# A change to a kernel

A Trainium2 kernel in raw Bass. Each change is traced through the code before it is run; then its result is given, and at the end why.

## The inputs

From the reference program:

~~~python
D_MODEL = 1024
BATCH = 1
SEQ = 512
DEPTH = 2
N_MIXERS = 3
HEAD_DIM = 64
DIFF_HEADS = D_MODEL // (2 * HEAD_DIM)
ATTN_QBLOCK = 128
DIL_HEADS = D_MODEL // HEAD_DIM
DIL_PATTERNS = ((128, 1), (512, 4), (2048, 16))
DIL_QBLOCK = 64
RWKV_HEADS = D_MODEL // HEAD_DIM
DECAY_LORA = 64
AAA_LORA = 64
GATE_LORA = 128
MEM_LEN = 256
XATT_HEADS = 4
D_FF = 2816
CONV_WIDTH = 3
ALPHA = (2 * DEPTH) ** 0.25
BETA = (8 * DEPTH) ** -0.25
LN_EPS = 1e-5
GN_EPS = 64e-5
NEG_INF = -1e30
N_A = len(range(0, DEPTH, N_MIXERS))
N_B = len(range(1, DEPTH, N_MIXERS))
N_C = len(range(2, DEPTH, N_MIXERS))
DEPTH_2 = 1
CHUNK = 64
GLA_HEADS = 4
GLA_DK = 64
GLA_DV = 128
GLA_GATE_RANK = 16
GLA_TAU = 16.0
ATT_HEADS = 8
ATT_DH = 64
IDX_HEADS = 8
IDX_DH = 32
TOPK_MAX = 256
Q_BLOCK = CHUNK
REL_BUCKETS = 32
REL_MAX_DIST = 128
N_GROUPS = 4
EXPERTS_PER_GROUP = 8
N_EXPERTS = N_GROUPS * EXPERTS_PER_GROUP
EXPERT_TOPK = 2
D_EXPERT = 128
EPS = 1e-6
GLA_QK_W = GLA_HEADS * GLA_DK
def setup_inputs(seed=0):
    out = dict(first_inputs(seed))
    for name, value in second_inputs(seed + 1).items():
        if name != "x":
            out[name + "_2"] = value
    return out
def setup_inputs(seed=0):
    import zlib
    import numpy as np
    out = dict(_drawn_inputs(seed))
    spreads = {}
    factors = {'diff_lambda': 5.7,
     'diff_subln': 3.174,
     'ffn_conv_b': 3.189,
     'g_gla_2': 10.674,
     'g_q_2': 8.0,
     'g_k_2': 8.0,
     'b_rg_2': 26.809,
     'b_re_2': 17.576,
     'rel_bias_2': 4.168,
     'g_ffn_2': 2.86}
    for name, (base, spread) in spreads.items():
        noise = np.random.default_rng([zlib.crc32(name.encode()), seed]).standard_normal(out[name].shape)
        drawn = base * np.exp(spread * noise) if base else spread * noise
        out[name] = jnp.asarray(drawn.astype(out[name].dtype))
    for name, factor in factors.items():
        out[name] = (out[name] * factor).astype(out[name].dtype)
    return out
~~~

## The kernel

This version passes the check below. Parts that the changes do not touch are left out, as marked.

~~~python
import math
from contextlib import ExitStack
import numpy as np
import concourse.bass as bass
from concourse import mybir
F32 = mybir.dt.float32
F32R = mybir.dt.float32r
I32 = mybir.dt.int32
ALU = mybir.AluOpType
ACT = mybir.ActivationFunctionType
AX_X = mybir.AxisListType.X
P = 128
T = 512
TT = T // P
# ... lines 15 to 19 left out
UC = 256
# ... lines 21 to 35 left out
DIFF_SLOPES = [2.0 ** -(h + 1) for h in range(DIFF_H)]
SLOPES = [2.0 ** (-8.0 * (h + 1) / DIL_H) for h in range(DIL_H)]
# ... lines 38 to 42 left out
class Lin:
    def __init__(self, base, step=0, reg=None):
        self.base, self.step, self.reg = base, step, reg
    def __add__(self, k):
        return Lin(self.base + k, self.step, self.reg)
    def __mul__(self, k):
        return Lin(self.base * k, self.step * k, self.reg)
    def half(self):
        assert self.step % 2 == 0
        return Lin(self.base // 2, self.step // 2, self.reg)
    @property
    def v(self):
        return self.base if self.reg is None or self.step == 0 else self.reg * self.step + self.base
    def at(self):
        return slice(self.base, self.base + 1) if self.reg is None or self.step == 0 else bass.ds(self.v, 1)
# ... lines 58 to 94 left out
def program(nc, a, out):
    with ExitStack() as ctx:
        base = (nc.sbuf_base + 31) // 32 * 32
        def at(name, kb, shape, dt=F32):
            return nc.alloc_sbuf_tensor_at(name, shape, dt, offset=base + int(kb * 1024))
# ... lines 100 to 102 left out
        xh = at("xh", 16, [P, KC, T], F32R)
        xl = at("xl", 32, [P, KC, T], F32R)
# ... lines 105 to 120 left out
        A0 = 146
# ... lines 122 to 150 left out
        x_e = [at(f"x_e{n}", kb, [P, 4 * M]) for n, kb in enumerate((A0, A0 + 4, 106, 110))]
        f_c = at("f_c", A0, [P, 2, T])
        f_g = at("f_g", A0 + 4, [P, 2, T])
        f_y = at("f_y", A0 + 24, [P, 2, T])
        i_q = at("i_q", A0, [P, 2, T])
        i_k = at("i_k", A0 + 4, [P, T])
        i_mask_of = at("i_mask_of", A0 + 9, [P, TT * (TT + 1) // 2 * P])
        s_k = at("s_k", A0 + 14, [P, TT, T])
        s_q = at("s_q", A0 + 22, [P, TT, T])
        q_n4 = at("q_n4", A0 + 38, [P, 2, TT, T])
        s_v = at("s_v", A0 + 30, [P, TT, T])
        g_q = at("g_q", A0 + 38, [P, 2, T])
        g_k = at("g_k", A0 + 42, [P, TT, UC])
        g_v = at("g_v", A0 + 46, [P, TT, T])
        g_r = at("g_r", A0 + 30, [P, TT, T])
        g_a = at("g_a", 138, [P, TT, UC])
        g_d = at("g_d", 200, [P, TT, UC])
        g_dec = at("g_dec", 204, [P, 2, 8])
        walpha = at("walpha", 205, [P, UC])
        sm_t = at("sm_t", A0 + 14, [P, T])
        e_z = at("e_z", A0, [P, KC, T])
        e_tok = at("e_tok", A0 + 16, [P, TT, D])
        rt_t = at("rt_t", 110, [36, T])
        route = at("route", 112, [P, ROUTE])
        m_lg = at("m_lg", A0 + 48, [P, TT, 36])
        m_rb = at("m_rb", A0 + 48.75, [P, 36])
        m_tmp = at("m_tmp", A0 + 49, [P, TT, GROUPS, PER_GROUP])
        m_e = at("m_e", A0 + 49.5, [P, 5, TT, PER_GROUP])
        m_g = at("m_g", A0 + 50.25, [P, 16, TT])
# ... lines 180 to 213 left out
        i_r = at("i_r", 142, [P, 2, T])
        ps = ctx.enter_context(nc.psum_tensor("ps", [P, 8, T], F32))
# ... lines 216 to 243 left out
        U_QI, U_SM, U_QA, U_KA, U_VA, U_RA, U_QB, U_KB, U_VB, U_GA, U_GB, U_BR, U_OUT, U_RT = (
# ... lines 245 to 249 left out
        drained = [sem("drained0"), sem("drained1")]
# ... lines 251 to 270 left out
        sm_done, wi_tr, wi_s, i_qk, i_relu, i_acc, i_cut, i_mask, i_edge = (
            sem(n) for n in ("sm_done", "wi_tr", "wi_s", "i_qk", "i_relu", "i_acc", "i_cut",
# ... lines 273 to 286 left out
        e_hi, e_lo, e_done, e_xtr, e_xhi, e_xlo, e_silu, e_prod, e_htr, e_hhi, e_hlo = (
            sem("e_" + n) for n in ("hi", "lo", "done", "xtr", "xhi", "xlo", "silu", "prod", "htr", "hhi", "hlo"))
# ... lines 289 to 295 left out
        def dil_units(pg, j):
# ... lines 297 to 301 left out
            group = pg // 2 + 1
            if pg % 2 == 0:
                return [(Lin(U_ATT[1] + first), None, 0, group)]
            return [(Lin(U_ATT[1] + first + k), None, k + 1, group) for k in range(2)]
# ... lines 306 to 365 left out
        def emptied(eng, u):
            eng.wait_ge(drained[slot_of(u)], (u.half() * 2 + 2).v)
# ... lines 368 to 383 left out
        def _(sp):
# ... lines 385 to 419 left out
            def next_values_out(half):
                for k in range(2):
                    emptied(sp, Lin(U_NEXT_MV[2 * half + k]))
# ... lines 423 to 454 left out
            def dil_load(u, pg, p, group):
                if group is None:
                    pair(u, lqkv, 3 * p * D + pg * P, (3 * p + 1) * D + pg * P)
                else:
                    square(u, lqkv, (3 * p + 2) * D + group * UC)
            for n, unit in enumerate(dil_first()):
                dil_load(*unit)
# ... lines 462 to 470 left out
            for pg, j in DIL_STEPS:
                for unit in dil_units(pg, j):
                    dil_load(*unit)
# ... lines 474 to 477 left out
            load(Lin(U_SM), (lambda s: raw[:, s, :, 0:40], w3[:, :, C_KI:C_KI + 40]),
                 (lambda s: raw[:, s, :, 64:80], w3[:, :, C_AL:C_AL + 16]))
            square(Lin(U_QA), w_in, C_QA)
# ... lines 481 to 484 left out
            square(Lin(U_KA), w_in, C_KA)
# ... lines 486 to 494 left out
            for n, (u, col) in enumerate(((U_QB, C_QB), (U_KB, C_KB), (U_VB, C_VB))):
# ... lines 496 to 525 left out
            def expert_weights(v, group):
                kind, g, half = EXPERT_UNITS[v]
                m, first = v % RAWS, group * PER_GROUP + g % PAIRS * 2
# ... lines 529 to 640 left out
        def _(act):
            def high(u, n=UC):
                s = slot_of(u)
                if u.step == 0 and u.base >= UNITS:
                    return
                act.wait_ge(raw_in[s], (u.half() * 32 + 32).v)
                if u.base >= 2:
                    act.wait_ge(chunk_done, (u * 2 + -2).v)
                act.activation(wh[:, s, 0:4, 0:n], raw[:, s, 0:4, 0:n], ACT.Copy).then_inc(hi_done, 1)
                act.activation(wh[:, s, 4:8, 0:n], raw[:, s, 4:8, 0:n], ACT.Copy).then_inc(hi_done, 1)
            def bank(j):
                return ps[:, j]
            def done(u, j):
                act.wait_ge(chunk_done, (u * 2 + (j + 1)).v)
            def copy_half(u, j, dst, func=ACT.Copy, scale=1.0):
                done(u, j)
                act.activation(dst(j), bank(j), func, scale=scale).then_inc(drained[slot_of(u)], 1)
            def copy_out(u, dst, func=ACT.Copy, scale=1.0):
                copy_half(u, 0, dst, func, scale)
                high(u + 2)
                copy_half(u, 1, dst, func, scale)
# ... lines 662 to 664 left out
            for c in range(KC):
                act.wait_ge(rows_landed[c // 2], 16)
                act.activation(xh[:, c], X[:, c], ACT.Copy).then_inc(xh_ready, 1)
                if c == 1:
                    high(Lin(0))
            high(Lin(1))
# ... lines 671 to 673 left out
            act.activation(subln8, par[:, 0, R_SUBLN:R_SUBLN + 1], ACT.Copy, scale=1 - LAMBDA_INIT)
# ... lines 675 to 680 left out
            def diff_store(u, role, j):
                g = u.base // 3
                copy_half(u, j, lambda j: (d_q, d_k)[role][:, g % 2, j],
                          scale=1.0 if role else 1 / DIFF_SLOPES[2 * g + j])
            def diff_exp(n):
# ... lines 686 to 689 left out
                for c in range(2):
                    act.activation((d_e, d_e1)[c][:, n % 3], d_t[:, b, c], ACT.Exp, bias=negm[:, b, c:c + 1],
                                   scale=0.125 * DIFF_SLOPES[h], accum_out=sums[:, b, c:c + 1]).then_inc(d_exp, 1)
# ... lines 693 to 699 left out
            def diff_head(h, stage):
# ... lines 701 to 708 left out
                elif stage == 1:
# ... lines 710 to 712 left out
                    act.activation(ps[:, 3], mean[:], ACT.Exp, scale=-0.5).then_inc(d_ln, 1)
                else:
                    act.wait_ge(d_on, h + 1)
                    act.activation(ps[:, 3], t2[:, 0], ACT.Copy, scale=subln8).then_inc(d_z, 1)
                    act.wait_ge(d_z, h + 1)
                    act.activation(ah[:, h], ps[:, 3], ACT.Copy).then_inc(ah_ready, 1)
            def diff_step(n):
                if n < DIFF_ITEMS:
                    diff_exp(n)
                    for u, role, q in diff_units(n):
                        if q == 1 and role < 2:
                            diff_store(u, role, 0)
                        if q == 3:
                            done(u, 1)
                            high(u + 2)
# ... lines 728 to 735 left out
            for u in range(3):
                if u < 2:
                    diff_store(Lin(u), u, 0)
                done(Lin(u), 1)
                high(Lin(u + 2))
# ... lines 741 to 747 left out
            def dil_project(u, pg, p, group):
                if group is None:
                    copy_half(u, 0, lambda j: l_q[:, pg % 2, p], scale=inv_slope[:, pg:pg + 1])
                    done(u, 1)
                    high(u + 2)
                    copy_half(u, 1, lambda j: l_k[:, pg % 2, p])
                else:
                    done(u, 1)
                    high(u + 2)
            def dil_exp(n, hd):
                m = n % 2
                act.wait_ge(l_negm, 2 * n + hd + 1)
                act.activation(l_e(n, hd), l_e(n, hd), ACT.Exp, bias=negm[:, hd, m:m + 1],
                               scale=0.125 * SLOPES[2 * (n // TT) + hd], accum_out=sums[:, hd, m:m + 1]
# ... lines 762 to 770 left out
            def dil_step(n, units):
# ... lines 772 to 785 left out
                for k, (u, pg, p, group) in enumerate(units):
                    if k == 0 and group is None:
                        copy_half(u, 0, lambda j: l_q[:, pg % 2, p], scale=inv_slope[:, pg:pg + 1])
                    if k == 0 and n >= 2:
                        dil_copy(n - 2, 2)
                    done(u, 1)
                    high(u + 2)
                    if group is None:
                        copy_half(u, 1, lambda j: l_k[:, pg % 2, p])
                if not units:
                    dil_copy(n - 2, 2)
            def next_values_high(half):
                def after(k):
                    u = Lin(U_NEXT_MV[2 * half + k])
                    done(u, 1)
                    high(u + 2)
                return after
            def norm(n, g_row, b_row=None, keep=False, memory=None, values=None):
# ... lines 804 to 818 left out
                act.activation(ps[:, RSTD], rstd[:], ACT.Exp, scale=-0.5).then_inc(ln_act, 1)
                for c in range(KC):
# ... lines 821 to 828 left out
                    if b_row is None:
                        act.activation(z, t2[:, c % 2], ACT.Copy, scale=par[:, 0, g_row + c:g_row + c + 1]
                                       ).then_inc(z_ready, 1)
                    else:
                        act.activation(by_class, as_u_j(t2[:, c % 2]), ACT.Identity,
                                       scale=par[:, 0, g_row + c:g_row + c + 1],
# ... lines 835 to 840 left out
                    else:
                        act.activation(xh[:, c], z, ACT.Copy).then_inc(xh_ready, 1)
# ... lines 843 to 847 left out
            def square_one(u, k, n, j):
                c = k * 2 + j
                act.wait_ge(drained[slot_of(u)], (u.half() * 2 + (j + 1)).v)
                act.wait_ge(acc_q_done, (c + KC * min(n, 6)).v)
                act.activation(t2[:, j:j + 1], X[:, c.at(), :], ACT.Square).then_inc(sq_done, 1)
            def residual(u0, n, early=None):
                def body(u, k):
                    square_one(u, k, n, 0)
                    done(u, 1)
                    high(u + 2)
# ... lines 858 to 863 left out
                done(Lin(u0 + 3), 1)
                high(Lin(u0 + 5))
            def skip(u, k):
                done(u, 1)
                high(u + 2)
# ... lines 869 to 873 left out
            def after_attention(layer):
                n0 = n = 3 * layer
                u0 = U_WO[layer]
                for k in range(2):
                    square_one(Lin(u0 + k), Lin(k), n, 0)
                    done(Lin(u0 + k), 1)
                    high(Lin(u0 + k + 2))
# ... lines 881 to 883 left out
                done(Lin(u0 + 2), 1)
                high(Lin(u0 + 4))
                square_one(Lin(u0 + 2), Lin(2), n, 1)
                squares(Lin(u0 + 3), Lin(3), n)
                done(Lin(u0 + 3), 1)
                high(Lin(u0 + 5))
                u0 = U_MEM[layer]
                def memory_unit(k):
                    u = Lin(u0 + k)
                    done(u, 0)
                    act.activation(x_k[:, 2 * k], bank(0)[:, 0:M], ACT.Copy).then_inc(drained[slot_of(u)], 1)
                    done(u, 1)
                    high(u + 2)
                    act.activation(x_k[:, 2 * k + 1], bank(1)[:, 0:M], ACT.Copy).then_inc(drained[slot_of(u)], 1)
                norm(n, R_LNG + 8 * n, R_LNB + 8 * n, memory=memory_unit)
                def queries(u, k):
                    for j in range(2):
                        done(u, j)
                        if j == 1:
                            high(u + 2)
                        act.activation(x_q[:, (k * 2 + j).at(), :], ps[:, j:j + 1],
                                       ACT.Copy).then_inc(drained[slot_of(u)], 1)
                over(act, U_MQ[layer], 4, queries)
                def cross_exp(i):
                    act.wait_ge(x_negm, TT * layer + i + 1)
                    for h in range(4):
                        at_ = 2048 + 1024 * (i % 2) + h * M
                        act.activation(x_e[i][:, h * M:(h + 1) * M], flat[:, at_:at_ + M], ACT.Exp,
                                       bias=negm[:, i % 2, h:h + 1], scale=1 / 16,
# ... lines 913 to 918 left out
                def values_out(k):
                    if layer == 0:
                        done(Lin(U_MV + k), 1)
                        high(Lin(U_MV + k + 2))
# ... lines 923 to 938 left out
                for part, width in enumerate(HIDDEN_PARTS):
                    def hidden(u, k):
# ... lines 941 to 943 left out
                        done(u, 0)
                        act.activation(f_c[:, b], bank(0), ACT.Identity, scale=w1, bias=bias).then_inc(f_cd, 1)
                        act.wait_ge(drained[s], (u.half() * 2 + 1).v)
                        act.activation(f_g[:, b], f_c[:, b], ACT.Gelu).then_inc(f_gd, 1)
                        done(u, 1)
                        high(u + 2)
                        act.wait_ge(drained[s], (u.half() * 2 + 2).v)
# ... lines 951 to 963 left out
            for unit in dil_first():
                dil_project(*unit)
# ... lines 966 to 969 left out
                    dil_copy(n, turn)
            dil_high(KC - 1)
            after_attention(1)
            norm(6, R_GMIX)
            def unit(u, dst, func=ACT.Copy, scale=1.0):
                copy_out(Lin(u), dst, func, scale)
            def pairs_of(x):
                return lambda j: x[:, 2 * j:2 * j + 2, :].rearrange("p t n -> p (t n)")
            unit(U_QI, lambda j: i_q[:, j])
            s = U_SM % 2
            done(Lin(U_SM), 0)
            act.activation(sm_t[0:80, :], ps[0:80, 0, :], ACT.Copy).then_inc(sm_done, 1)
            done(Lin(U_SM), 1)
            high(Lin(U_SM + 2))
            act.activation(i_k[:], ps[:, 1], ACT.Copy).then_inc(drained[s], 1)
            act.sem_inc(drained[s], 1)
# ... lines 986 to 1000 stand in the diff
                    done(u, j)
                    if j == 1:
                        high(u + 2)
                    act.activation(g_v[:, 2 * j:2 * j + 2, k * UC:(k + 1) * UC],
                                   bank(j).rearrange("p (t n) -> p t n", t=2), ACT.Copy
                                   ).then_inc(drained[slot_of(u)], 1)
            for k in range(2):
                unit(U_RA + k, lambda j: g_r[:, 2 * k + j], ACT.Silu)
            exp_and_ln()
            for j in range(2):
                act.wait_ge(g_mm, j + 1)
                act.activation(pairs_of(g_d)(j), ps[:, 4 + j], ACT.Abs).then_inc(g_abs, 1)
            for j in range(2):
                act.wait_ge(g_abs, 1 + j)
                act.activation(pairs_of(g_d)(j), pairs_of(g_d)(j), ACT.Exp, scale=-1.0).then_inc(g_abs, 1)
            for j in range(2):
# ... lines 1017 to 1030 stand in the diff
                    act.wait_ge(g_ll, h - 1)
                act.activation(zz[:, h % 2], ps[:, 4 + h], ACT.Copy).then_inc(g_sq, 1)
                act.activation(t2[:, h % 2], ps[:, 4 + h], ACT.Square).then_inc(g_sq, 1)
            def gla_rstd(h):
                act.wait_ge(g_st_mm, h + 1)
                if h >= 1:
                    act.wait_ge(g_ln, 2 * h)
                act.activation(mean[:], ps[:, 4 + h], ACT.Ln, bias=eps_rms).then_inc(g_ln, 1)
                act.wait_ge(g_ln, 2 * h + 1)
                if h >= 1:
                    act.wait_ge(g_n, h)
                act.activation(rstd[:], mean[:], ACT.Exp, scale=-0.5).then_inc(g_ln, 1)
            def gla_high(h):
                act.wait_ge(g_y, h + 1)
                act.activation(gh[:, h], zz[:, h % 2], ACT.Copy).then_inc(g_hh, 1)
            gla_squares(0)
            gla_squares(1)
            act.wait_ge(g_o, TT)
# ... lines 1049 to 1057 stand in the diff
            def shared_values(k, j):
                u = Lin(U_VB + k)
                done(u, j)
# ... lines 1061 to 1077 stand in the diff
                shared_values(1, j)
            act.wait_ge(q_mm, 8)
            for n in (1, 0):
                act.activation(q_n4[:, n], ps[:, 4 - 4 * n:8 - 4 * n], ACT.Ln, bias=eps_rms).then_inc(q_ln, 1)
            for n in range(2):
                act.wait_ge(q_ln, 2 - n)
                act.activation(q_n4[:, n], q_n4[:, n], ACT.Exp, scale=-0.5).then_inc(q_ln, 1)
            def shared_exp(n, hd):
                w, m = P * (n % TT + 1), n % 2
                act.wait_ge(s_negm, 2 * n + hd + 1)
                act.activation(s_e(n, hd)[:, 0:w], s_e(n, hd)[:, 0:w], ACT.Exp, bias=negm[:, hd, m:m + 1], scale=0.125,
# ... lines 1089 to 1095 left out
            def gate_raw(u, k, j):
                done(u, j)
                if j == 1:
                    high(u + 2)
# ... lines 1100 to 1102 left out
                act.activation(dst, bank(j), ACT.Copy).then_inc(drained[slot_of(u)], 1)
            def gate(u, k, halves=range(2)):
                for j in halves:
                    done(u, j)
                    if j == 1:
                        high(u + 2, P if u.base + 2 >= U_BR else UC)
                    act.activation(gate_b[:, 2 * k + j], bank(j), ACT.Sigmoid).then_inc(drained[slot_of(u)], 1)
# ... lines 1110 to 1125 left out
            def gate_late(k):
                for j in range(2):
                    act.wait_ge(drained[(U_GA + k) % 2], (U_GA + k) // 2 * 2 + j + 1)
# ... lines 1129 to 1135 left out
            def branch(u, k, n=P):
                done(u, 1)
                high(u + 2, n)
                act.wait_ge(b_sum, (k + 1).v)
                act.activation(xh[:, k.at(), :], zz[:, k.base % 2:k.base % 2 + 1, :], ACT.Copy).then_inc(xh_ready, 1)
# ... lines 1141 to 1153 left out
            done(Lin(U_RT), 0)
# ... lines 1155 to 1200 left out
        def _(dve):
            def bank(j):
                return ps[:, j]
            def done(u, j):
                dve.wait_ge(chunk_done, (u * 2 + (j + 1)).v)
# ... lines 1206 to 1210 left out
            for c in range(KC):
                dve.wait_ge(xh_ready, c + 1)
                dve.tensor_tensor(xl[:, c], X[:, c], xh[:, c].bitcast(F32), ALU.subtract).then_inc(xl_ready, 1)
# ... lines 1214 to 1224 left out
            def diff_values(u, j):
                done(u, j)
                dve.tensor_copy(d_v[:, u.base // 3 % 2, 2 * j:2 * j + 2, :], bank(j).rearrange("p (t n) -> p t n", t=2)
                                ).then_inc(drained[slot_of(u)], 1)
# ... lines 1229 to 1275 left out
            def dil_values(u, p, group):
                for j in range(2):
                    done(u, j)
                    dve.tensor_copy(l_v[:, group % 2, p, 2 * j:2 * j + 2, :], bank(j).rearrange("p (t n) -> p t n", t=2)
                                    ).then_inc(drained[slot_of(u)], 1)
# ... lines 1281 to 1304 left out
            def dil_step(n, units):
# ... lines 1306 to 1312 left out
                for u, pg, p, group in units:
                    if group is not None:
                        dil_values(u, p, group)
# ... lines 1316 to 1319 left out
            def scale_input(c, r):
                x_hi, x_lo, out = xh[:, c.at(), :].bitcast(F32), xl[:, c.at(), :].bitcast(F32), X[:, c.at(), :]
# ... lines 1322 to 1327 left out
            def update(u, k, r=None, n=None):
# ... lines 1329 to 1332 left out
                for j in range(2):
# ... lines 1334 to 1337 left out
                    done(u, j)
                    if r == 3:
                        dve.tensor_tensor(by_class(xc), by_class(xc), classes(psum), ALU.add).then_inc(drained[s], 1)
                    else:
                        dve.tensor_tensor(xc, xc, psum, ALU.add).then_inc(drained[s], 1)
                    if n is not None and c.base < KC - 1:
                        last = c.base == KC - 2
                        if n < 6:
                            own(drained[s], u.half() * 2 + (j + 1))
# ... lines 1347 to 1356 left out
            def next_values_copy(half):
                def after(k):
# ... lines 1359 to 1361 left out
                    for j in range(2):
                        done(u, j)
                        dve.tensor_copy(next_v[:, j, k, :], bank(j)[:, 0:UC]).then_inc(drained[slot_of(u)], 1)
                return after
            def norm(n, rms=False, keep=False, values=None):
# ... lines 1367 to 1379 left out
                for c in range(KC + 1):
# ... lines 1381 to 1391 left out
                    if e >= 0 and not keep:
                        dve.wait_ge(xh_ready, KC * event + e + 1)
                        dve.tensor_tensor(xl[:, e], e_z[:, e] if n == 7 else ps[:, 2 + e % 2], xh[:, e].bitcast(F32),
                                          ALU.subtract).then_inc(xl_ready, 1)
            def after_attention(layer):
# ... lines 1397 to 1409 left out
                def cross_values(k):
# ... lines 1411 to 1413 left out
                    for j in range(2):
                        done(u, j)
                        dve.tensor_copy(x_v[:, j, k * UC:(k + 1) * UC], bank(j)[:, 0:UC]
                                        ).then_inc(drained[slot_of(u)], 1)
# ... lines 1418 to 1455 left out
                for part, width in enumerate(HIDDEN_PARTS):
                    def hidden(u, k):
# ... lines 1458 to 1462 left out
                        dve.scalar_tensor_tensor(out=f_c[:, b, 1:T], in0=bank(0)[:, 0:T - 1], scalar=w0,
                                                 in1=f_c[:, b, 1:T], op0=ALU.mult, op1=ALU.add).then_inc(f_left, 1)
                        own(f_left, F + 1)
                        dve.scalar_tensor_tensor(out=f_c[:, b, 0:T - 1], in0=bank(0)[:, 1:T], scalar=w2,
                                                 in1=f_c[:, b, 0:T - 1], op0=ALU.mult, op1=ALU.add
                                                 ).then_inc(drained[s], 1)
                        done(u, 1)
                        dve.wait_ge(f_gd, (F + 1).v)
                        dve.tensor_tensor(f_y[:, b], f_g[:, b], bank(1), ALU.mult).then_inc(drained[s], 1)
# ... lines 1472 to 1482 left out
            for u, pg, p, group in dil_first():
                if group is not None:
                    dil_values(u, p, group)
# ... lines 1486 to 1497 left out
            for m in range(8 * (TT - 1)):
                i, h = m // 8 + 1, m % 8
                w = P * (i + 1)
                dve.wait_ge(i_relu, m + 1)
                if h == 0:
                    dve.tensor_scalar(i_m(i, 0, w), i_r[:, m % 2, 0:w], wi_row[:, i, h:h + 1], None, ALU.mult
                                      ).then_inc(i_acc, 1)
                else:
                    own(i_acc, m)
                    dve.scalar_tensor_tensor(out=i_m(i, 0, w), in0=i_r[:, m % 2, 0:w], scalar=wi_row[:, i, h:h + 1],
                                             in1=i_m(i, 0, w), op0=ALU.mult, op1=ALU.add).then_inc(i_acc, 1)
                if h == 7:
                    own(i_acc, m + 1)
# ... lines 1511 to 1531 left out
            for j in range(2):
                dve.wait_ge(g_ex, j + 1)
                half = slice(2 * j, 2 * j + 2)
                dve.tensor_tensor(g_d[:, half, :], g_d[:, half, :], g_k[:, half, :], ALU.mult).then_inc(g_kd, 1)
# ... lines 1536 to 1547 left out
            def gla_scale(h):
# ... lines 1549 to 1552 left out
                dve.scalar_tensor_tensor(out=z, in0=z, scalar=par[:, 0, R_GGLA:R_GGLA + 1], in1=g_r[:, h],
# ... lines 1554 to 1562 left out
            for n in range(8):
                if n % 4 == 0:
                    dve.wait_ge(q_ln, 3 + n // 4)
                x, row = ((s_q, R_GQ), (s_k, R_GK))[n // 4]
# ... lines 1567 to 1596 left out
            def branch(u, k):
# ... lines 1598 to 1600 left out
                for j in range(2):
                    done(u, j)
                    dve.tensor_tensor(t2[:, j:j + 1], (gate_a, gate_b)[j][:, k.at(), :],
                                      ps[:, j:j + 1], ALU.mult).then_inc(drained[s], 1)
                own(drained[s], u.half() * 2 + 2)
                dve.tensor_tensor(zz[:, b], t2[:, 0], t2[:, 1], ALU.add).then_inc(b_sum, 1)
                dve.wait_ge(xh_ready, (k + (KC * MIXED + 1)).v)
                dve.tensor_tensor(xl[:, k.at(), :], zz[:, b:b + 1], xh[:, k.at(), :].bitcast(F32), ALU.subtract
# ... lines 1609 to 1621 left out
            done(Lin(U_RT), 1)
            dve.tensor_tensor(m_lg[:], bank(1)[:, 0:TT * 36].rearrange("p (t n) -> p t n", t=TT),
                              m_rb[:].unsqueeze(1).to_broadcast([P, TT, 36]), ALU.add).then_inc(drained[U_RT % 2], 1)
            own(drained[U_RT % 2], U_RT + 1)
            dve.sem_inc(drained[U_RT % 2], 1)
# ... lines 1627 to 1733 left out
            def sorted_low(tile, half):
                dve.wait_ge(e_xhi, 2 * tile + half + 1)
                c = slice(4 * half, 4 * half + 4)
# ... lines 1737 to 1751 left out
            def hidden_low(g):
                two = slice(g % PAIRS * 2, g % PAIRS * 2 + 2)
# ... lines 1754 to 1783 left out
        def _(pe):
            def begin(u):
                pe.wait_ge(lo_done, (u + 1).v)
                return slot_of(u)
            def free(u, j):
                if u.base >= 1:
                    before = u + -1
                    pe.wait_ge(drained[slot_of(before)], (before.half() * 2 + (j + 1)).v)
# ... lines 1792 to 1797 left out
            def columns(u, hi, lo, kcs=KC, width=T, ready=None, count=2):
                s = begin(u)
                def product(j, kc):
                    cols = slice(j * P, (j + 1) * P)
                    if kc == 0:
                        free(u, j)
                    mm = triple(ps[:, j, 0:width], wh[:, s, kc, cols], wl[:, s, kc, cols],
                                hi[:, kc], lo[:, kc], kc == 0, kc == kcs - 1)
                    if kc == kcs - 1:
                        mm.then_inc(chunk_done, 1)
                if ready:
                    for kc in range(kcs):
                        ready(kc)
                        for j in range(count):
                            product(j, kc)
                else:
                    for j in range(count):
                        for kc in range(kcs):
                            product(j, kc)
            def rows(u, hi, lo, tiles=TT, bank=0):
                s = begin(u)
                for t in range(tiles):
                    rows_of(u, s, t, hi, lo, TT // tiles, bank)
            def rows_of(u, s, t, hi, lo, halves=1, bank=0):
                j, side = (t // 2, t % 2) if halves == 1 else (t, 0)
                last = side == 2 - halves
                if side == 0 and bank == 0:
                    free(u, j)
                for kc in range(KC):
                    mm = triple(ps[:, bank + j, side * UC:(side + 1) * UC],
                                hi[:, kc, t * P:(t + 1) * P], lo[:, kc, t * P:(t + 1) * P], wh[:, s, kc], wl[:, s, kc],
                                kc == 0, kc == KC - 1)
                if last:
                    mm.then_inc(chunk_done, 1)
            def quarter(u, group, q):
                s = slot_of(u)
                if q == 0:
                    begin(u)
                if group is not None:
                    rows_of(u, s, q, xh, xl)
                    return
                j = q // 2
                cols = slice(j * P, (j + 1) * P)
                if q % 2 == 0:
                    free(u, j)
                for kc in range(4 * (q % 2), 4 * (q % 2) + 4):
                    mm = triple(ps[:, j], wh[:, s, kc, cols], wl[:, s, kc, cols], xh[:, kc], xl[:, kc],
                                kc == 0, kc == KC - 1)
                if q % 2:
                    mm.then_inc(chunk_done, 1)
            def split_ready(event):
                return lambda kc: pe.wait_ge(xl_ready, KC * event + kc + 1)
            def diff_scores(n):
                h, i, par_ = n // TT, n % TT, n // 8 % 2
                if n % 8 == 0:
                    emptied(pe, Lin(3 * (n // 8)))
                    emptied(pe, Lin(3 * (n // 8) + 1))
                if n >= 1:
                    pe.wait_ge(d_scored, 2 * n)
                for c in range(2):
                    half = slice(64 * c, 64 * c + 64)
# ... lines 1859 to 1867 left out
            def diff_head(h, stage):
                if stage == 0:
                    if h % 2 == 0:
                        emptied(pe, Lin(3 * (h // 2) + 2))
# ... lines 1872 to 1883 left out
            def diff_step(n):
                if n < DIFF_ITEMS:
                    diff_scores(n)
                    for u, role, q in diff_units(n):
                        quarter(u, 0 if role == 2 else None, q)
# ... lines 1889 to 1893 left out
            def differential(ready):
                columns(Lin(0), xh, xl, ready=ready)
                columns(Lin(1), xh, xl)
                rows(Lin(2), xh, xl)
# ... lines 1898 to 1904 left out
            def dil_scores(n):
                j, par_ = n % TT, n // TT % 2
                cols = slice(j * P, (j + 1) * P)
                if n >= 1:
                    pe.wait_ge(l_scored, 4 * n)
                for hd in range(2):
                    part = slice(64 * hd, 64 * hd + 64)
                    pe.matmul(ps[:, 4 + hd], l_q[part, par_, 0, cols], l_k[part, par_, 0, :], start=True, stop=True)
                for p in (1, 2):
                    for hd in range(2):
                        part = slice(64 * hd, 64 * hd + 64)
# ... lines 1916 to 1919 left out
            def dil_flip(n, turn):
                if turn < 2:
                    pe.wait_ge(l_mix, 2 * n + turn + 1)
                if n == DIL_TAIL and turn == 1:
                    emptied(pe, Lin(U_WO[1] - 1))
                    emptied(pe, Lin(U_WO[1] - 2))
# ... lines 1926 to 1933 left out
            def dil_mix(n):
                pg, j = n // TT, n % TT
                group = pg // 2 % 2
# ... lines 1937 to 1939 left out
                for k in range(6):
                    for hd in range(2):
                        cols = slice(64 * (2 * (pg % 2) + hd), 64 * (2 * (pg % 2) + hd) + 64)
                        value = l_v[:, group, 0, k, cols] if k < TT else l_v[:, group, k - 3, j, cols]
# ... lines 1944 to 1948 left out
            def dil_step(n, units):
                dil_scores(n)
                for q in range(TT):
                    if units:
                        u, _, _, group = units[0]
                        quarter(u, group, q)
                    if n >= 2 and q < 3:
                        dil_flip(n - 2, q)
                for u, _, _, group in units[1:]:
                    for q in range(TT):
                        quarter(u, group, q)
                if n >= 2:
                    dil_mix(n - 2)
            def dilated(ready):
                for unit, (u, _, _, group) in enumerate(dil_first()):
                    if group is None:
                        columns(u, xh, xl, ready=ready if unit == 0 else None)
                    else:
                        rows(u, xh, xl)
                emptied(pe, u + -1)
                emptied(pe, u)
# ... lines 1970 to 1975 left out
            def stats(n):
# ... lines 1977 to 1981 left out
                pe.wait_ge(drained[last % 2], last // 2 * 2 + 2)
# ... lines 1983 to 1985 left out
            def next_value_rows(half):
                for k in range(2):
                    rows(Lin(U_NEXT_MV[2 * half + k]), mh, ml, tiles=2)
            def after_attention(layer):
# ... lines 1990 to 1992 left out
                columns(Lin(u0), ah, al, ready=lambda kc: pe.wait_ge(got, kc + 1))
                columns(Lin(u0 + 1), ah, al)
                columns(Lin(u0 + 2), ah, al)
                columns(Lin(u0 + 3), ah, al)
                pe.wait_ge(ml_done, 4 * (layer + 1))
                stats(n0)
                for k in range(4):
                    columns(Lin(U_MEM[layer] + k), mh, ml, width=M)
                first = split_ready(n0 + 1)
                over(pe, U_MQ[layer], 4, lambda u, k: columns(u, xh, xl, ready=first if k.base == 0 else None))
                emptied(pe, Lin(U_MQ[layer] + 2))
                emptied(pe, Lin(U_MQ[layer] + 3))
# ... lines 2005 to 2018 left out
                def values(k):
                    if layer == 0:
                        rows(Lin(U_MV + k), mh, ml, tiles=2)
# ... lines 2022 to 2030 left out
                if layer == 0:
                    emptied(pe, Lin(U_MV + 2))
# ... lines 2033 to 2040 left out
                for c in range(KC):
                    if c >= 4:
                        pe.wait_ge(x_al, KC * layer + c - 3)
                    if c == 6 and layer == 0:
                        emptied(pe, Lin(U_MV + 3))
# ... lines 2046 to 2049 left out
                over(pe, U_MO[layer], 4, lambda u, k: columns(
# ... lines 2051 to 2055 left out
                for part, width in enumerate(HIDDEN_PARTS):
                    first = split_ready(n0 + 2) if part == 0 else None
                    over(pe, u0, width, lambda u, k: columns(u, xh, xl, ready=first if k.base == 0 else None))
                    over(pe, u0 + width, 4, lambda u, k: columns(
# ... lines 2060 to 2073 left out
                pe.matmul(ps[:, SQUARE], mean_d, t2[:, 1], start=False, stop=True).then_inc(stat_mm, 1)
            for c in range(KC):
                pe.wait_ge(sq_done, KC * 6 + c + 1)
                pe.matmul(ps[:, 5], mean_d, zz[:, c % 2], start=c == 0, stop=c == KC - 1
                          ).then_inc(keep_mm, 1)
            columns(Lin(U_QI), xh, xl, ready=split_ready(6))
            columns(Lin(U_SM), xh, xl, count=1)
            pe.wait_ge(sm_done, 1)
            free(Lin(U_SM), 1)
            pe.matmul(ps[:, 1], rep32[0:32, :], sm_t[0:32, :], start=True, stop=True
                      ).then_inc(chunk_done, 1)
# ... lines 2085 to 2100 stand in the diff
                columns(Lin(U_RA + k), xh, xl)
            pe.wait_ge(i_relu, 8 * (TT - 1))
            pe.wait_ge(wa_in, 48)
            for t in range(TT):
                mm = pe.matmul(ps[:, 4 + t // 2, (t % 2) * UC:(t % 2 + 1) * UC], sm_t[64:81, t * P:(t + 1) * P],
                               walpha[64:81, :], start=True, stop=True)
# ... lines 2107 to 2112 stand in the diff
                               start=True, stop=True)
                if t % 2:
                    mm.then_inc(g_mm, 1)
            for b in range(2):
                for p in range(2):
                    for ch in range(TT):
                        part = slice(64 * b, 64 * b + 64)
# ... lines 2120 to 2126 stand in the diff
                for h in (2 * p, 2 * p + 1):
                    for c in range(8):
                        part = slice(64 * (c % 2), 64 * (c % 2) + 64)
                        mm = pe.matmul(ps[64 * (h % 2):64 * (h % 2) + 64, 4 + 2 * p + c % 2, c // 2 * P:(c // 2 + 1) * P],
# ... lines 2131 to 2137 stand in the diff
                for c in range(8):
                    mm = pe.matmul(ps[:, 4 + h, 64 * c:64 * (c + 1)], g_st[part, h // 2, c, :],
                                   g_q[part, h // 2, 64 * c:64 * (c + 1)], start=True, stop=True)
                mm.then_inc(g_o, 1)
# ... lines 2142 to 2154 stand in the diff
                if n == 4:
                    emptied(pe, Lin(U_VB))
                    emptied(pe, Lin(U_VB + 1))
                pe.matmul(ps[:, (n + 4) % 8], half_mean, q_n4[:, n // 4, n % 4], start=True, stop=True
                          ).then_inc(q_mm, 1)
            def shared_scores(n):
                p, i = n // TT, n % TT
                if i == 0:
                    pe.wait_ge(q_n, 5 + p)
                if n >= 1:
                    pe.wait_ge(s_scored, 2 * n)
                for hd in range(2):
                    part = slice(64 * hd, 64 * hd + 64)
                    pe.matmul(ps[:, 4 + hd, 0:P * (i + 1)], s_q[part, p, i * P:(i + 1) * P], s_k[part, p, 0:P * (i + 1)],
# ... lines 2169 to 2189 left out
            columns(Lin(U_GA), xh, xl)
            for n in range(SHARED_STEPS + 2):
# ... lines 2192 to 2196 left out
                if n < SHARED_STEPS:
                    quarter(Lin(U_GA + 1 + n // 4), None, n % 4)
                else:
                    for q in range(2):
                        quarter(Lin(U_GB + 1), None, 2 * (n - SHARED_STEPS) + q)
                if n >= 2:
                    shared_mix(n - 2)
            for k in range(2, 4):
                columns(Lin(U_GB + k), xh, xl)
            pe.wait_ge(s_ll, TT)
            pe.wait_ge(g_ll, TT)
            def branch(u, k):
                s = begin(u)
# ... lines 2210 to 2218 left out
            over(pe, U_OUT, 4, lambda u, k: columns(u, xh, xl, ready=first if k.base == 0 else None))
            square_stats()
            columns(Lin(U_RT), xh, xl, ready=split_ready(8), count=1)
# ... lines 2222 to 2281 left out
            def down(v, g):
# ... lines 2283 to 2287 left out
                for part in range(2):
                    for e in range(2):
                        cols = slice(e * D + part * T, e * D + (part + 1) * T)
# ... lines 2291 to 2327 left out
def by_chunk(rows):
    return np.ascontiguousarray(rows.reshape(rows.shape[0], KC, P).transpose(2, 1, 0))
def parameters(inputs):
    par = np.zeros((P, 3, P), np.float32)
    for row, name in ((R_LNG, "ln_g"), (R_LNB, "ln_b"), (R_GMIX, "g_mix_2"), (R_GFFN, "g_ffn_2"),
                      (R_SUBLN, "diff_subln"), (R_GGLA, "g_gla_2")):
        rows = inputs[name].reshape(-1, P)
        par[:, 0, row:row + rows.shape[0]] = rows.T
# ... lines 2336 to 2358 left out
~~~

## The check

Each version is built for the chip and then run in the instruction-level simulator with its race detector on. The run must end, and the outputs must be finite and agree with the reference within bounds. A version can fail by a data race, a semaphore race, a deadlock, NaN or inf, wrong values, a read of memory that it has not written, or a refusal by the build. The simulator fills memory that was never written with NaN and refuses most reads of bytes that still belong to an earlier tile. The race detector takes semaphore waits and drains, with what follows from them, as order. Queue order serves between TensorE's matmuls and transposes, except in the row-tile case below; on another engine it does not order a compute instruction's write after an earlier compute instruction's read, whatever the distance. It also counts as data races, when nothing orders them, two engines on one PSUM bank and 32-partition quadrant, reads included; two matmuls from different row tiles of one tiling mode into one bank and quadrant; and two Pool instructions in which different Q7 cores both read or both write the same 16 partitions, the cores being counted from each operand's start partition. A wait on an engine's compute instruction covers its earlier compute instructions. Most reads of SBUF or PSUM bytes last written under another tensor's name are refused, padding included.

## Change 1, to the kernel above

~~~diff
--- before.py
+++ after.py
@@ -986,15 +986,26 @@
             act.wait_ge(wi_tr, 1)
             act.activation(wi_row, ps[:, 4, 0:32].rearrange("p (t n) -> p t n", t=TT), ACT.Copy, scale=1 / 16
                            ).then_inc(wi_s, 1)
-            for m in range(8 * (TT - 1)):
-                i = m // 8 + 1
-                act.wait_ge(i_qk, m + 1)
-                if m >= 2:
-                    act.wait_ge(i_acc, m - 1)
-                act.activation(i_r[:, m % 2, 0:P * (i + 1)], ps[:, 4 + m % 4, 0:P * (i + 1)], ACT.Relu
-                               ).then_inc(i_relu, 1)
-            unit(U_QA, lambda j: g_q[:, j], scale=1 / 8)
-            unit(U_KA, pairs_of(g_k))
+            def index_relus(group):
+                for m in range(4 * group, 4 * group + 4):
+                    i = m // 8 + 1
+                    act.wait_ge(i_qk, m + 1)
+                    if m >= 2:
+                        act.wait_ge(i_acc, m - 1)
+                    act.activation(i_r[:, m % 2, 0:P * (i + 1)], ps[:, 4 + m % 4, 0:P * (i + 1)], ACT.Relu
+                                   ).then_inc(i_relu, 1)
+            index_relus(0)
+            index_relus(1)
+            copy_half(Lin(U_QA), 0, lambda j: g_q[:, j], scale=1 / 8)
+            index_relus(2)
+            high(Lin(U_QA + 2))
+            copy_half(Lin(U_QA), 1, lambda j: g_q[:, j], scale=1 / 8)
+            index_relus(3)
+            index_relus(4)
+            copy_half(Lin(U_KA), 0, pairs_of(g_k))
+            index_relus(5)
+            high(Lin(U_KA + 2))
+            copy_half(Lin(U_KA), 1, pairs_of(g_k))
             for k in range(2):
                 u = Lin(U_VA + k)
                 for j in range(2):
@@ -1017,14 +1028,15 @@
                 act.wait_ge(g_abs, 3 + j)
                 act.activation(pairs_of(g_d)(j), pairs_of(g_d)(j), ACT.Ln, bias=ones[:, 0:1]).then_inc(g_abs, 1)
             unit(U_QB, lambda j: s_q[:, j])
+            unit(U_QB + 1, lambda j: s_q[:, 2 + j])
             for j in range(2):
                 act.wait_ge(g_mm, j + 3)
                 act.activation(pairs_of(g_d)(j), ps[:, 6 + j], ACT.Exp).then_inc(g_ex, 1)
             act.wait_ge(g_mm, 5)
             for j in range(2):
                 act.activation(g_dec[:, j], ps[:, 4 + j, 0:8], ACT.Exp, scale=1 / 16).then_inc(g_ex, 1)
-            unit(U_QB + 1, lambda j: s_q[:, 2 + j])
             unit(U_KB, lambda j: s_k[:, j])
+            unit(U_KB + 1, lambda j: s_k[:, 2 + j])
             def gla_squares(h):
                 act.wait_ge(g_o, h + 1)
                 if h >= 2:
@@ -1049,9 +1061,6 @@
             for s in range(2):
                 act.wait_ge(drained[s], (U_QB + s) // 2 * 2 + 2)
             act.activation(q_n4[:, 0], s_q[:], ACT.Square).then_inc(q_sq, 1)
-            unit(U_KB + 1, lambda j: s_k[:, 2 + j])
-            gla_rstd(0)
-            gla_rstd(1)
             for s in range(2):
                 act.wait_ge(drained[s], (U_KB + s) // 2 * 2 + 2)
             act.activation(q_n4[:, 1], s_k[:], ACT.Square).then_inc(q_sq, 1)
@@ -1061,17 +1070,19 @@
                 act.activation(s_v[:, 2 * j:2 * j + 2, k * UC:(k + 1) * UC],
                                bank(2 * k + j).rearrange("p (t n) -> p t n", t=2), ACT.Copy
                                ).then_inc(drained[slot_of(u)], 1)
+            gla_rstd(0)
+            gla_rstd(1)
+            done(Lin(U_VB), 1)
+            high(Lin(U_VB + 2))
             for h in range(2):
                 gla_high(h)
                 gla_squares(h + 2)
-            done(Lin(U_VB), 1)
-            high(Lin(U_VB + 2))
+            for j in range(2):
+                shared_values(0, j)
             gla_rstd(2)
             gla_rstd(3)
             gla_high(2)
             gla_high(3)
-            for j in range(2):
-                shared_values(0, j)
             done(Lin(U_VB + 1), 1)
             high(Lin(U_VB + 3))
             for j in range(2):
@@ -2085,16 +2096,25 @@
             for t in range(TT):
                 tr = pe.transpose(ps[:, 4, t * 8:(t + 1) * 8], sm_t[32:40, t * P:(t + 1) * P], ident[32:40, 32:40])
             tr.then_inc(wi_tr, 1)
+            def index_scores(group):
+                for m in range(4 * group, 4 * group + 4):
+                    i, h = m // 8 + 1, m % 8
+                    rows_ = slice(32 * (h % 4), 32 * (h % 4) + 32)
+                    if m >= 4:
+                        pe.wait_ge(i_relu, m - 3)
+                    pe.matmul(ps[:, 4 + m % 4, 0:P * (i + 1)], i_q[rows_, h // 4, i * P:(i + 1) * P],
+                              i_k[rows_, 0:P * (i + 1)], start=True, stop=True).then_inc(i_qk, 1)
+            emptied(pe, Lin(U_SM))
+            quarter(Lin(U_QA), None, 0)
             pe.wait_ge(wi_s, 1)
-            for m in range(8 * (TT - 1)):
-                i, h = m // 8 + 1, m % 8
-                rows_ = slice(32 * (h % 4), 32 * (h % 4) + 32)
-                if m >= 4:
-                    pe.wait_ge(i_relu, m - 3)
-                pe.matmul(ps[:, 4 + m % 4, 0:P * (i + 1)], i_q[rows_, h // 4, i * P:(i + 1) * P],
-                          i_k[rows_, 0:P * (i + 1)], start=True, stop=True).then_inc(i_qk, 1)
-            columns(Lin(U_QA), xh, xl)
-            rows(Lin(U_KA), xh, xl)
+            index_scores(0)
+            for q in range(1, TT):
+                quarter(Lin(U_QA), None, q)
+                index_scores(q)
+            for q in range(TT):
+                quarter(Lin(U_KA), 0, q)
+                if q < 2:
+                    index_scores(4 + q)
             for k in range(2):
                 rows(Lin(U_VA + k), xh, xl)
             for k in range(2):
@@ -2107,6 +2127,7 @@
                 if t % 2:
                     mm.then_inc(g_mm, 1)
             columns(Lin(U_QB), xh, xl)
+            columns(Lin(U_QB + 1), xh, xl)
             for t in range(TT):
                 pe.wait_ge(g_la, t // 2 + 1)
                 mm = pe.matmul(ps[:, 6 + t // 2, (t % 2) * UC:(t % 2 + 1) * UC], later, g_a[:, t, :],
@@ -2120,7 +2141,7 @@
                         mm = pe.matmul(ps[:, 4 + b, p * 4 + ch:p * 4 + ch + 1], g_a[part, ch, p * P:(p + 1) * P],
                                        ones[part, 0:1], start=True, stop=True)
             mm.then_inc(g_mm, 1)
-            columns(Lin(U_QB + 1), xh, xl)
+            columns(Lin(U_KB), xh, xl)
             pe.wait_ge(g_kd, 2)
             pe.wait_ge(g_ex, 4)
             for p in range(2):
@@ -2131,7 +2152,7 @@
                                        g_d[part, c // 2, 64 * h:64 * h + 64], g_v[part, c // 2, P * h:P * (h + 1)],
                                        start=True, stop=True)
                 mm.then_inc(g_mm, 1)
-            columns(Lin(U_KB), xh, xl)
+            columns(Lin(U_KB + 1), xh, xl)
             pe.wait_ge(g_state, 16)
             for h in range(TT):
                 part = slice(64 * (h % 2), 64 * (h % 2) + 64)
@@ -2142,13 +2163,15 @@
             def gla_stats(h):
                 pe.wait_ge(g_sq, 2 * h + 2)
                 pe.matmul(ps[:, 4 + h], mean_p, t2[:, h % 2], start=True, stop=True).then_inc(g_st_mm, 1)
-            columns(Lin(U_KB + 1), xh, xl)
+            rows(Lin(U_VB), xh, xl)
             gla_stats(0)
             gla_stats(1)
-            rows(Lin(U_VB), xh, xl)
-            gla_stats(2)
-            gla_stats(3)
-            rows(Lin(U_VB + 1), xh, xl, bank=2)
+            s = begin(Lin(U_VB + 1))
+            for t in range(TT):
+                if t == 3:
+                    gla_stats(2)
+                    gla_stats(3)
+                rows_of(Lin(U_VB + 1), s, t, xh, xl, bank=2)
             pe.wait_ge(q_sq, 2)
             pe.wait_ge(g_ln, 2 * TT)
             for n in range(8):
~~~

### Trace

1. The hunks, in order.
   - ACT, index part: the 24 relus are cut into six groups of four, mixed with the halves of `U_QA` (`g_q`) and `U_KA` (`g_k`). Touches banks 0, 1 and 4 to 7, `i_r`, `i_qk`, `i_relu`, `i_acc`, `drained`.
   - ACT: `unit(U_QB + 1)` moves ahead of the `g_ex` exponentials, and `unit(U_KB + 1)` follows `unit(U_KB)`. Touches `s_q[:, 2:4]`, `s_k[:, 2:4]`.
   - ACT: `gla_rstd(0)` and `gla_rstd(1)` move after the `s_k` square; `high(U_VB + 2)` moves ahead of `gla_high(0)`.
   - ACT: `shared_values(0, j)` moves from behind `gla_high(3)` to ahead of `gla_rstd(2)`. Touches `s_v`, banks 0 and 1, `drained`.
   - PE: `index_scores` groups are mixed with quarters of `U_QA` and `U_KA`, and `emptied(U_SM)` is added.
   - PE: `U_QB + 1`, `U_KB`, `U_KB + 1` and `U_VB` each move earlier; `gla_stats(2)` and `gla_stats(3)` go inside `U_VB + 1` at t == 3.

2. Index part: is there a wait cycle between PE and ACT? `index_scores(0)` (m = 0..3) waits only for `wi_s`. ACT runs relus 0 and 1. PE does quarter 1, which raises `chunk_done` for QA half 0, then scores 4..7, waiting for `i_relu` up to 4. ACT's `copy_half(U_QA, 0)` follows relu group 1 and finds that half done. PE quarter 2, then scores 8..11, needs `i_relu` 5..8, given by relu group 1. Quarter 3 completes QA half 1; `high(Lin(U_QA + 2))` waits for `chunk_done` 2·U_QA + 2, which quarter 3 supplies. Scores 12..15 need `i_relu` 9..12, from relu group 2, issued before that `high`. No cycle here.

3. Last trips: `U_KA` q = 0 then scores 16..19 (needs `i_relu` 16, group 3), q = 1 then scores 20..23 (needs 20, group 4). ACT runs group 4 before `copy_half(U_KA, 0)`, whose `chunk_done` comes after q = 1. Group 5 needs `i_qk` 24 and `i_acc` up to 22, from the DVE loop. `U_KA` does need `lo_done`; ACT's `high(U_SM + 2)`, which is `high(U_KA)`, is issued before `wi_s`, but the place of the matching low part is in lines left out. If that low part followed the 24-trip DVE loop, PE would stop before score 16; the printed lines do not show that.

4. Does `quarter` fit the shape of `rows` for KA? With group 0 it calls `rows_of(u, s, q, xh, xl)`, which writes banks 0 and 1 and raises `chunk_done` at t = 1 and t = 3, two increments as before. `emptied(U_SM)` is met by the ACT copy of `i_k` with its `drained` increment plus `act.sem_inc(drained[s], 1)`, both ahead of the wait on `wi_tr`, and `tr.then_inc(wi_tr, 1)` is before PE's wait. It also orders the copy of `i_k` before the scores. Closed.

5. PSUM: scores use `ps[:, 4 + m % 4]` while quarters use banks 0 and 1, so ACT reading bank 0 meets no score's write of it, and `free` makes the next unit's quarter wait until that half is drained. The row tile changes with h % 4, and so does the bank, m % 4. No two row tiles share a bank within a group, and reuse of a bank waits for `i_relu`. Closed.

6. Gate part: PE writes `U_QB + 1` after `U_QB`. `free` waits for `U_QB` to drain, which ACT does next. `g_mm` 3 and 4 come after it on PE and ACT waits for them after `unit(U_QB + 1)`, so the two orders agree. `U_KB` precedes the state products and needs `U_QB + 1` drained, also done. ACT reaches `unit(U_KB)` only after `g_mm` 5, which PE issues before `U_KB`. Agreement again.

7. Bytes of `s_k`: 4·512·4 is 8 KiB at A0 + 14, over `sm_t` at A0 + 14 to A0 + 16. The last printed read of `sm_t` is the `walpha` product on PE; the `U_KB` chunk is a later PE instruction that ACT waits on, and the Trainium skill's TensorE page says matmuls complete in program order. Closed. The square into `q_n4[:, 1]` covers A0 + 46 to A0 + 54, which is `g_v`; `act.wait_ge(g_o, TT)` stands ahead of it, after the `g_v` products. Closed.

8. Statistics: PE runs `U_VB`, then `gla_stats(0)` and `(1)`. ACT's `gla_rstd(0)` waits for `g_st_mm` 1, after both squares. `gla_stats(2)` waits for `g_sq` 6, raised by `gla_squares(2)` behind `gla_high(0)`. `U_VB + 1` tiles 0..2 write banks 2 and 3, so they need no drain of `U_VB`. No cycle in the printed lines; where the low part of `U_VB` is made is left out.

9. Moved `shared_values(0, j)`: who owns the bytes of `s_v` then? `s_v = at("s_v", A0 + 30, [P, TT, T])` and `g_r = at("g_r", A0 + 30, [P, TT, T])` are the same 8 KiB. The function does only `done(u, j)` and the copy into `s_v[:, 2 * j:2 * j + 2, k * UC:(k + 1) * UC]`. For k = 0, j = 1 it writes rows 2 and 3, columns 0..255: the first 1 KiB of `g_r[:, 2]` and of `g_r[:, 3]`.

10. Is `g_r` still needed? DVE's `gla_scale(h)` has `in1=g_r[:, h]` for head h. In the old order `gla_high(2)` and `gla_high(3)`, waiting for `g_y` 3 and 4, stood before the copy. Now only `gla_high(0)` and `gla_high(1)` precede it, so `g_y` is known to be 2: heads 0 and 1 are safe, 2 and 3 are not. `done(U_VB, 1)` asks only for PE.

11. Can DVE have read `g_r[:, 2]` first anyway? Head 2 is normalised by the `rstd` that `gla_rstd(2)` writes, and ACT issues `gla_rstd(2)` after the copies. The wait lines at the head of `gla_scale` are left out, but the result needs that value, and ACT's `g_ln` increment carries the earlier ACT copies with it. So the read comes after the overwrite, in order, and meets bytes last written under the name `s_v`. Head 3 does the same.

12. Weighing: the first certain fault is `gla_scale(2)` reading `g_r[:, 2]` after `s_v` took its bytes. That is a refused read. A data race is the form if the multiplication by `g_r` were not behind `g_ln`; a hang rests only on the left-out place of the low parts. The forecast is a read of memory holding another tensor's data.

Verdict before the run: it reads memory that it has not written, or goes out of bounds (chance of passing: 4 in 100).

### Result

The version read memory that it had not written, or went out of bounds.

~~~text
RuntimeError: Attempt to read data for sbuf tensor g_r_113 (id: 70) accessed memory that's potentially conflicting with
  - s_v_109 (line 99, 
~~~

## Trying a fix

Steps 9 to 11 found this: the message's `g_r` is the tensor read and `s_v` the conflicting one; the text is cut. `shared_values(0, j)` must follow `g_y` 4, which `gla_high(3)` waits for; `shared_values(1, j)` already stands behind it.

~~~diff
--- before.py
+++ after.py
@@ -1078,10 +1078,10 @@
                 gla_high(h)
                 gla_squares(h + 2)
-            for j in range(2):
-                shared_values(0, j)
             gla_rstd(2)
             gla_rstd(3)
             gla_high(2)
             gla_high(3)
+            for j in range(2):
+                shared_values(0, j)
             done(Lin(U_VB + 1), 1)
             high(Lin(U_VB + 3))
~~~

After `gla_high(3)` all four heads have finished with `g_r`, so both `s_v` copies are safe. PE needs no drain of `U_VB` before `gla_stats(3)`, because `U_VB + 1` uses banks 2 and 3; its drain is asked for only at n == 4. Reaching head 2's read suggests that `begin(Lin(U_VB + 1))` passed. What remains is a fault later in the left-out DVE or shared-attention lines, which seems unlikely. Chance of passing: 88 in 100.

The patched version passed the check.

The pass confirms that `shared_values(0, j)` stood too early; the patched version was not run on a chip. The patch cures the fault but gives up the early copies. The cause's "must follow `g_y` 4" is too broad: the j = 0 copy writes rows 0 and 1, which `g_y` 2 covers if the left-out increments of `g_y` follow each head's read, and could then stay (not run); only j = 1 needs 4. The forecast's "head 2's read" is likely; the message names no head.

## Why change 1 failed

Two tensors may share bytes only while, for each shared byte, every read of the first tensor's value is ordered before the second tensor's write of that byte. The offsets `A0 + 30` in the two `at(...)` lines set this. Before change 1, `gla_high(2)` and `gla_high(3)` stood ahead of the copies and protected `g_r`.

A chip would likely be harmed too: the gate values of heads 2 and 3 in columns 0 to 255 would be replaced by `s_v` values, giving wrong numbers (not run).

The trace in hindsight. The forecast before the run was right. Steps 9 to 11 decided it.

Step 11 rested on left-out lines of `gla_scale` for how DVE waits, and step 10 on an unseen increment of `g_y`; the message bears out that `s_v` was written before `g_r` was read. The doubts of steps 3 and 8, that the low parts for `U_KA` or `U_VB` might stall PE, are settled: the patched version keeps both orders on PE and ran to the end.

To carry over. When a copy into a tensor is moved earlier in a kernel with hand-placed SBUF addresses, look for every tensor whose bytes overlap it and check that the last read of the bytes the copy writes is ordered before the new position, by a wait there or by what earlier waits imply.
